# A change to a kernel

A Trainium2 kernel in raw Bass. Each change is traced through the code before it is run; then its result is given, and at the end why.

## The inputs

From the reference program:

~~~python
D_MODEL = 1024
BATCH = 1
SEQ = 512
DEPTH = 1
CHUNK = 64
N_MEM = 256
EPS = 1e-6
A_HEADS = 16
A_KV_HEADS = 2
A_HEAD_DIM = 64
A_GROUP = A_HEADS // A_KV_HEADS
WINDOW = 128
WIN_CHUNKS = WINDOW // CHUNK
KEY_SPAN = WIN_CHUNKS * CHUNK
REL_BUCKETS = 32
REL_MAX_DIST = WINDOW
X_HEADS = 4
X_HEAD_DIM = 128
POOL_WINDOWS = (2, 4, 8, 16)
POOL_GROUPS = len(POOL_WINDOWS)
POOL_GROUP_DIM = 128
POOL_WIDTH = POOL_GROUPS * POOL_GROUP_DIM
N_BRANCH = 3
D_FF = -(-8 * D_MODEL // 768) * 256
A_Q = A_HEADS * A_HEAD_DIM
A_KV = A_KV_HEADS * A_HEAD_DIM
X_Q = X_HEADS * X_HEAD_DIM
IN_COLS = A_Q + 2 * A_KV + X_Q + POOL_WIDTH + N_BRANCH * D_MODEL
kernel_name = "hybrid_swa_sink_pool_memxattn_block"
_drawn_inputs = setup_inputs
def setup_inputs(seed: int = 0) -> dict:
    key = jax.random.key(seed)
    ks = jax.random.split(key, 24)
    f32 = jnp.float32
    def nrm(k, shape, fan_in):
        return jax.random.normal(k, shape, f32) * (fan_in ** -0.5)
    def gain(k, shape):
        return jnp.ones(shape, f32) + 0.02 * jax.random.normal(k, shape, f32)
    L = DEPTH
    return {
        "x": jax.random.normal(ks[0], (BATCH, SEQ, D_MODEL), f32),
        "mem": jax.random.normal(ks[1], (BATCH, N_MEM, D_MODEL), f32),
        "norm_mix_pre": gain(ks[2], (L, D_MODEL)),
        "norm_mix_post": gain(ks[3], (L, D_MODEL)),
        "norm_mem": gain(ks[4], (L, D_MODEL)),
        "w_in": nrm(ks[5], (L, D_MODEL, IN_COLS), D_MODEL),
        "rel_bias": 0.1 * jax.random.normal(ks[6], (REL_BUCKETS, A_HEADS), f32),
        "attn_sinks": 0.5 * jax.random.normal(ks[7], (L, A_HEADS), f32),
        "w_mem_kv": nrm(ks[8], (L, D_MODEL, 2 * X_Q), D_MODEL),
        "w_pool_map": nrm(ks[9], (L, POOL_GROUPS, POOL_GROUP_DIM, POOL_GROUP_DIM), POOL_GROUP_DIM),
        "pool_scale": gain(ks[10], (L, POOL_WIDTH)),
        "w_branch_a": nrm(ks[11], (L, A_Q, D_MODEL), A_Q),
        "w_branch_x": nrm(ks[12], (L, X_Q, D_MODEL), X_Q),
        "w_branch_p": nrm(ks[13], (L, POOL_WIDTH, D_MODEL), POOL_WIDTH),
        "w_out": nrm(ks[14], (L, D_MODEL, D_MODEL), D_MODEL),
        "norm_ffn_pre": gain(ks[15], (L, D_MODEL)),
        "norm_ffn_post": gain(ks[16], (L, D_MODEL)),
        "w_ffn_gate": nrm(ks[17], (L, D_MODEL, D_FF), D_MODEL),
        "w_ffn_up": nrm(ks[18], (L, D_MODEL, D_FF), D_MODEL),
        "w_ffn_down": nrm(ks[19], (L, D_FF, D_MODEL), D_FF),
    }
def setup_inputs(seed=0):
    import zlib
    import numpy as np
    out = dict(_drawn_inputs(seed))
    spreads = {}
    factors = {'norm_mix_pre': 3.073,
     'norm_mix_post': 3.653,
     'norm_mem': 8.0,
     'rel_bias': 14.997,
     'attn_sinks': 64.0,
     'pool_scale': 9.841,
     'norm_ffn_pre': 3.447,
     'norm_ffn_post': 51.976}
    for name, (base, spread) in spreads.items():
        noise = np.random.default_rng([zlib.crc32(name.encode()), seed]).standard_normal(out[name].shape)
        drawn = base * np.exp(spread * noise) if base else spread * noise
        out[name] = __import__('jax').numpy.asarray(drawn.astype(out[name].dtype))
    for name, factor in factors.items():
        out[name] = (out[name] * factor).astype(out[name].dtype)
    return out
~~~

## The kernel

This version passes the check below. Parts that the changes do not touch are left out, as marked.

~~~python
import math
from contextlib import ExitStack
import numpy as np
import concourse.bass as bass
from concourse import mybir
F32 = mybir.dt.float32
F32R = mybir.dt.float32r
BF16 = mybir.dt.bfloat16
ALU = mybir.AluOpType
ACT = mybir.ActivationFunctionType
AX_X = mybir.AxisListType.X
P = 128
SEQ, D, N_MEM = 512, 1024, 256
TT, MT, KT = SEQ // P, N_MEM // P, D // P
CHUNK = 64
NC_ = SEQ // CHUNK
A_HEADS, HD, GROUPS = 16, 64, 2
KEYS = 2 * CHUNK
X_HEADS = 4
# ... lines 20 to 23 left out
EPS = 1e-6
# ... lines 25 to 30 left out
PIN_COL = QX_COL + X_HEADS * P
GATE_COL = PIN_COL + 4 * P
A_UNITS = GROUPS * NC_
X_UNITS = X_HEADS * 2
# ... lines 35 to 42 stand in the diff
    nb, n = REL_BUCKETS // 2, np.abs(rel)
    exact = nb // 2
    large = exact + (np.log(np.maximum(n, 1) / exact) / np.log(KEYS / exact) * (nb - exact)).astype(np.int32)
    ids = (rel > 0) * nb + np.where(n < exact, n, np.minimum(large, nb - 1))
# ... lines 47 to 53 stand in the diff
    steps += [[("pin", g)] for g in range(4)]
    def gates(jp):
        return [[("gate", 6 * jp + 2 * b + i)] for b in range(3) for i in range(2)]
    def merge(jp):
        a = [[("a", 2 * jp)], [("a", 2 * jp + 1)]]
# ... lines 59 to 64 stand in the diff
    n = len(steps)
    stream = [("step", s) for s in range(n)]
    for c, at in ((1, n - 2), (0, n - 6)):
        stream[at:at] = [("out", 2 * c), ("out", 2 * c + 1)]
    stream += [("out", k) for k in range(4, KT)]
# ... lines 70 to 76 stand in the diff
    NS = len(steps)
    tiles = [t for s in steps for t in s]
    tile_no = {t: n for n, t in enumerate(tiles)}
    step_end = np.cumsum([len(s) for s in steps]).tolist()
    at_stream = {g: n for n, g in enumerate(stream)}
    UNIT0 = steps.index([("q", 5)])
# ... lines 83 to 89 stand in the diff
    def row_bcast(v, n=D):
        return ap(v, 0, [[0, P], [1, n]])
    BASE = 16512
    def sb(name, kb, shape, dt=F32):
        return nc.alloc_sbuf_tensor_at(name, shape, dt, offset=BASE + int(kb * KB))
    raw = [sb(f"raw{i}", 8 * i, [P, 2, 1024]) for i in range(2)]
# ... lines 96 to 98 left out
    hT_hi, hT_lo = sb("hT_hi", 40, [P, KT, SEQ], F32R), sb("hT_lo", 56, [P, KT, SEQ], F32R)
    memT_hi, memT_lo = sb("memT_hi", 72, [P, KT, N_MEM], F32R), sb("memT_lo", 80, [P, KT, N_MEM], F32R)
    gates = sb("gates", 72, [P, 12, SEQ])
    k_dup = sb("k_dup", 96, [P, GROUPS, CHUNK + SEQ])
    v_c = sb("v_c", 100.5, [P, NC_, P])
    bias = sb("bias", 104.5, [P, GROUPS, 4, KEYS])
    mv = sb("mv", 108.5, [P, MT, X_HEADS, P])
    probs = [sb(f"probs{i}", 112.5 + 2 * i, [P, 4, P]) for i in range(2)]
    probsT = sb("probsT", 116.5, [P, 4, P])
    pooled = [sb(f"pooled{i}", 118.5 + 2.0625 * i, [P, PAD + SEQ]) for i in range(4)]
    vT = sb("vT", 118.5, [P, CHUNK + SEQ])
# ... lines 110 to 118 stand in the diff
    op_hi, op_lo = sb("op_hi", 176, [P, 4, SEQ], F32R), sb("op_lo", 184, [P, 4, SEQ], F32R)
    mvT = sb("mvT", 176, [P, X_HEADS, N_MEM])
# ... lines 121 to 124 left out
    mk = sb("mk", 200, [P, X_HEADS, N_MEM])
# ... lines 126 to 140 left out
    wd_hi = [sb(f"wd_hi{k}", a, [P, D], F32R) for k, a in enumerate(down_at)]
    wd_lo = [sb(f"wd_lo{k}", a + 4, [P, D], F32R) for k, a in enumerate(down_at)]
# ... lines 143 to 149 stand in the diff
        small_at[0] += 32 * math.ceil(4 * int(np.prod(shape[1:])) / 32) / KB
        return t
    sink = small("sink", [P, GROUPS, 4])
# ... lines 153 to 158 stand in the diff
    row_max = [small(f"row_max{i}", [P, 4]) for i in range(2)]
    neg_max = [small(f"neg_max{i}", [P, 4]) for i in range(2)]
    sink_gap = [small(f"sink_gap{i}", [P, 4]) for i in range(2)]
    row_sum = [small(f"row_sum{i}", [P, 4]) for i in range(2)]
    denom = [small(f"denom{i}", [P, 4]) for i in range(2)]
# ... lines 164 to 170 stand in the diff
        pair = [ctx.enter_context(nc.psum_tensor(f"pair{i}", [P, 2, SEQ], F32)) for i in range(4)]
        def bk(i):
            return pair[i // 2][:, i % 2, :]
        def row_bank(t, h):
            return bk(2 * PAIR_OF[t] + h)
        scores = pair[2]
# ... lines 177 to 183 stand in the diff
        rel_loaded, rel_built, rel_saved, bias_loaded = (sem(n) for n in ("rel_loaded", "rel_built", "rel_saved", "bias_loaded"))
        smalls_loaded = sem("smalls_loaded")
# ... lines 186 to 192 stand in the diff
        scores_full, scores_read, neg_max_ready, exps_done = (sem(n) for n in ("scores_full", "scores_read", "neg_max_ready", "exps_done"))
        probs_ready, probs_turned, probsT_ready = (sem(n) for n in ("probs_ready", "probs_turned", "probsT_ready"))
        o_full, o_hi_done, o_split = sem("o_full"), sem("o_hi_done"), sem("o_split")
        pool_diff_ready, map_hi_done = sem("pool_diff_ready"), sem("map_hi_done")
        sigmoid_ready, mixed_ready, mrg_hi_done, mrg_split = (sem(n) for n in ("sigmoid_ready", "mixed_ready", "mrg_hi_done", "mrg_split"))
        out_full, rows_gained, x1_ready = sem("out_full"), sem("rows_gained"), sem("x1_ready")
        ffn_full, silu_ready, prod_ready, f_hi_done, f_split = (sem(n) for n in ("ffn_full", "silu_ready", "prod_ready", "f_hi_done", "f_split"))
        down_used, down_full, result_ready, stored = (sem(n) for n in ("down_used", "down_full", "result_ready", "stored"))
# ... lines 201 to 205 left out
        def chunk_halves(first):
            kind, n = first
            if kind in ("out", "down"):
                w = w_out if kind == "out" else w_down
                return [w[P * (n + i):P * (n + i + 1), :] for i in range(2)]
            if kind == "ffn":
                v, col = (gate_v, up_v)[(n // 2) % 2], 2 * P * (n // 4)
            else:
                t, i = steps[n][0]
                if t == "p":
                    return [v[:, :, P * i:P * i + 2 * P] for v in (wp_v, wx_v)]
                if t == "mem":
                    v, col = w_mem_v, P * i
                elif t == "a":
                    v, col = wa_v, P * i
                elif t == "gate":
                    v, col = w_in_v, GATE_COL + D * (i % 6 // 2) + 2 * P * (i // 6)
                else:
                    v, col = w_in_v, {"k": K_COL, "q": 0, "qx": QX_COL, "pin": PIN_COL}[t] + P * i
            return [v[:, 4 * h:4 * h + 4, col:col + 2 * P] for h in range(2)]
        def raw_view(s):
            r = raw[s // 2 % 2]
            if stream[s][0] in ("out", "down"):
                return r[:, s % 2, :]
            return r[:, :, :].rearrange("p a (k c) -> p (a k) c", c=2 * P)[:, :, P * (s % 2):P * (s % 2) + P]
        def split_at(s):
            kind, n = stream[s]
            if kind == "step":
                return w_hi[n % 3][:, :, :], w_lo[n % 3][:, :, :]
            if kind == "ffn":
                return w_hi[n % 4][:, :, :], w_lo[n % 4][:, :, :]
            if kind == "out":
                return wo_hi[n][:, :], wo_lo[n][:, :]
            return wd_hi[n % ND][:, :], wd_lo[n % ND][:, :]
        def wait_split_free(eng, s):
            kind, n = stream[s]
            if kind == "step" and n >= 3:
                eng.wait_ge(tile_full, step_end[n - 3])
            elif kind == "out" and n < 4:
                eng.wait_ge(tile_full, tile_no[("gate", 23)] + 1)
            elif kind == "out":
                eng.wait_ge(tile_full, len(tiles))
                eng.wait_ge(mrg_split, KT)
            elif kind == "ffn" and n < 3:
                eng.wait_ge(tile_full, len(tiles))
            elif kind == "ffn" and n == 3:
                eng.wait_ge(out_full, TT)
            elif kind == "down" and n == 0:
                eng.wait_ge(rows_turned, E_V + 2 * TT)
            elif kind == "down" and n < 4:
                eng.wait_ge(ffn_full, 2 * FT - 4 + n)
            elif kind == "down" and n < ND:
# ... lines 258 to 266 stand in the diff
            eng.wait_ge(weights_hi, s + 1)
            hi, lo = split_at(s)
            eng.tensor_tensor(lo, raw_view(s), hi.bitcast(F32), ALU.subtract).then_inc(weights_split, 1)
# ... lines 270 to 275 left out
        def o_at(u, hi):
            kind, a, b = unit_of(u)
            if kind == "a":
                return (oa_hi if hi else oa_lo)[:, 4 * a:4 * a + 4, CHUNK * b:CHUNK * b + CHUNK]
            return (ox_hi if hi else ox_lo)[:, a, 2 * P * b:2 * P * b + 2 * P]
        def o_psum(u):
# ... lines 282 to 296 stand in the diff
            return t[:, bass.ds(n, 1), :].rearrange("p a b -> p (a b)")
        block = ctx.enter_context(nc.Block())
# ... lines 299 to 324 stand in the diff
            sp.dma_start(rel_dram, rel_row[:, :]).then_inc(rel_saved, 16)
            for i in range(4 * GROUPS):
                if i % 3 == 0:
                    load_chunk(6 + i // 3)
                if i == 0:
                    sp.wait_ge(rel_saved, 16)
# ... lines 331 to 338 left out
            sp.wait_ge(tile_full, len(tiles))
            for t in range(TT):
                sp.dma_start(x1[:, t, :], x[P * t:P * t + P, :]).then_inc(x_again[t], 16)
            sp.dma_start(g_post_b[:, :], row_bcast(g_mix_post)).then_inc(gain_loaded["post"], 16)
            sp.dma_start(g_ffn_pre_b[:, :], row_bcast(g_ffn_pre)).then_inc(gain_loaded["ffn_pre"], 16)
            for c in range(FFN0 // 2, FFN0 // 2 + 2):
                load_chunk(c)
            with sp.Fori(1, FT // 2) as f:
                for j, v in enumerate((gate_v, up_v)):
                    c = FFN0 // 2 + j
                    sp.wait_ge(weights_split, 2 * c - 2 + 4 * f)
                    for h in range(2):
                        sp.dma_start(raw[c % 2][:, h, :].rearrange("p (k n) -> p k n", k=4),
                                     v[:, 4 * h:4 * h + 4, bass.ds(2 * P * f, 2 * P)]).then_inc(raw_in[c % 2], 16)
            sp.wait_ge(x1_ready, TT)
            sp.dma_start(g_post_b[:, :], row_bcast(g_ffn_post)).then_inc(gain_loaded["ffn_post"], 16)
            for c in range(at_stream[("down", 0)] // 2, chunks):
                load_chunk(c)
            for t in range(TT):
                for h in range(2):
                    sp.wait_ge(result_ready, 2 * t + h + 1)
                    sp.dma_start(out[P * t:P * t + P, 512 * h:512 * h + 512], x1[:, t, 512 * h:512 * h + 512])\
                      .then_inc(stored, 16)
            sp.wait_ge(stored, 32 * TT)
# ... lines 363 to 369 stand in the diff
            pool.wait_ge(pool_chain, 1)
            pool.affine_select(out=ident[:, :], in_=ident[:, :], compare_op=ALU.not_equal, fill=1.0, base=0,
# ... lines 372 to 376 left out
            def link(ins):
                chain[0] += 1
                ins.then_inc(pool_chain, 1)
                pool.wait_ge(pool_chain, chain[0])
            def inverse_rms(n):
                c = norm_part[n]
                pool.wait_ge(squares_summed, c + 1)
                link(pool.tensor_scalar(meansq[:, n:n + 1], part_meansq[:, c:c + 1], 1.0, EPS, ALU.mult, ALU.add))
                if norm_parts[n] == 2:
                    pool.wait_ge(squares_summed, c + 2)
# ... lines 387 to 393 stand in the diff
                pool.memset(pooled[i][:, 0:PAD], 0.0).then_inc(pads_ready, 1)
            pool.wait_ge(pads_ready, 6)
            for g, w in enumerate(POOL_WINDOWS):
                src = pooled[g % 2]
                pool.wait_ge(tile_copied, copied_no[("pin", g)])
                if g >= 1:
                    pool.wait_ge(tile_full, tile_no[("map", g - 1)] + 1)
# ... lines 401 to 408 left out
                pool.tensor_tensor(diff[:, PAD:], diff[:, PAD:], src[:, PAD:], ALU.subtract).then_inc(pool_diff_ready, 1)
            for n in range(NORM_MIX, NORM_MIX + 3 * TT):
                inverse_rms(n)
        def diff_at(g):
# ... lines 413 to 418 stand in the diff
            act.activation(warm[:, :], minus_half[:, :], ACT.Square).then_inc(warmed, 1)
            def mean_square(src, n, scratch, h=0):
                c = norm_part[n] + h
                act.activation(scratch, src, ACT.Square, scale=1.0 / math.sqrt(D),
                               accum_out=part_meansq[:, c:c + 1]).then_inc(squares_summed, 1)
                act.wait_ge(squares_summed, c + 1)
            def turn_hi(e):
                act.wait_ge(rows_turned, e + 1)
                act.activation(turned_at(e, True), as4(bk(4 + e % 4)), ACT.Copy).then_inc(turned_hi, 1)
            def probsT_copy(u):
# ... lines 429 to 431 left out
                act.activation(probsT[:, :, :], as4(bk(6)), ACT.Copy).then_inc(probsT_ready, 1)
# ... lines 433 to 449 left out
            def o_hi(u):
                act.wait_ge(o_full, u + 1)
                act.activation(o_at(u, True), o_psum(u), ACT.Copy).then_inc(o_hi_done, 1)
            def take(t):
                kind, i = t
                n = tile_no[t]
# ... lines 456 to 463 stand in the diff
                        for half in range(2):
                            ins = act.activation(k_dup[64 * half:64 * half + 64, g, CHUNK:],
                                                 src[64 * g:64 * g + 64, :], ACT.Copy)
                    ins.then_inc(tile_copied, 1)
                elif kind == "v":
                    act.activation(vT[:, CHUNK:], src, ACT.Copy).then_inc(tile_copied, 1)
                elif kind == "q":
                    act.activation(q[:, i // 2, :, i % 2, :], src.rearrange("p (c t) -> p c t", c=NC_), ACT.Copy)\
                        .then_inc(tile_copied, 1)
                elif kind == "qx":
                    act.activation(qx[:, i, :], src, ACT.Copy).then_inc(tile_copied, 1)
                elif kind == "pin":
# ... lines 476 to 478 left out
                    act.activation(pooled[i % 2][:, PAD:], src, ACT.Copy).then_inc(tile_copied, 1)
                elif kind == "gate":
                    if i >= 12:
                        act.wait_ge(mrg_split, 2 * (i // 6) - 2)
                    act.activation(gates[:, i % 12, :], src, ACT.Copy).then_inc(tile_copied, 1)
                elif kind == "map":
                    act.activation(op_hi[:, i, :], src, ACT.Copy, scale=scale_p[:, i:i + 1]).then_inc(map_hi_done, 1)
            def sigmoids(j):
                for b in range(3):
                    i = 6 * (j // 2) + 2 * b + j % 2
                    act.wait_ge(tile_copied, copied_no[("gate", i)])
                    v = gates[:, i % 12, :]
                    act.activation(v, v, ACT.Sigmoid).then_inc(sigmoid_ready, 1)
            def merged_hi(j):
                act.wait_ge(mixed_ready, j + 1)
# ... lines 494 to 507 stand in the diff
            done = 2
            for s in range(NS):
# ... lines 510 to 520 left out
                    probsT_copy(u - 1)
                if s >= 1:
# ... lines 523 to 531 stand in the diff
                    exps(u)
                if steps[s][0][0] == "a":
                    sigmoids(steps[s][0][1])
# ... lines 535 to 590 left out
        def _(dve):
            chain = [0]
            def link(ins):
                chain[0] += 1
                ins.then_inc(vec_chain, 1)
                dve.wait_ge(vec_chain, chain[0])
            def norm_rows(dst, src, n, gain):
                dve.wait_ge(rstd_ready, n + 1)
                dve.scalar_tensor_tensor(out=dst, in0=src, scalar=rstd[:, n:n + 1], in1=gain, op0=ALU.mult,
                                         op1=ALU.mult).then_inc(rows_normed, 1)
            def turn_lo(e):
                dve.wait_ge(turned_hi, e + 1)
                dve.tensor_tensor(turned_at(e, False), as4(bk(4 + e % 4)), turned_at(e, True).bitcast(F32),
# ... lines 604 to 610 stand in the diff
                dve.wait_ge(scores_full, u + 1)
                if kind == "a":
# ... lines 613 to 620 left out
                    dve.scalar_tensor_tensor(out=pr[:, :, :].rearrange("p (a b) k -> p a b k", a=2),
# ... lines 622 to 624 left out
                                             op0=ALU.mult, op1=ALU.add).then_inc(scores_read, 1)
# ... lines 626 to 653 left out
            def map_lo(g):
                dve.wait_ge(map_hi_done, g + 1)
                dve.scalar_tensor_tensor(out=op_lo[:, g, :], in0=bk(tile_no[("map", g)] % 4), scalar=scale_p[:, g:g + 1],
                                         in1=op_hi[:, g, :].bitcast(F32), op0=ALU.mult, op1=ALU.subtract)\
                   .then_inc(tile_merged, 1)
            def merge(t):
# ... lines 660 to 663 left out
                dve.wait_ge(tile_full, n + 1)
# ... lines 665 to 667 left out
                dst = mixed[j % 2] if kind == "a" else part
                dve.tensor_tensor(dst[:, :], bk(n % 4), gate, ALU.mult).then_inc(tile_merged, 1)
                dve.wait_ge(tile_merged, merged_no[t])
                if kind != "a":
                    ins = dve.tensor_tensor(mixed[j % 2][:, :], mixed[j % 2][:, :], part[:, :], ALU.add)
# ... lines 673 to 676 left out
            def merged_lo(j):
                dve.wait_ge(mrg_hi_done, j + 1)
# ... lines 679 to 698 stand in the diff
            for s in range(NS):
# ... lines 700 to 706 left out
                if s - 1 == X_AFTER[-1]:
                    turned_x(TT - 1)
# ... lines 709 to 722 stand in the diff
                    dve.wait_ge(rel_loaded, 16)
                    ranges = bucket_ranges()
                    for n, (a, b, bucket) in enumerate(ranges):
# ... lines 726 to 729 left out
                if s == 11:
# ... lines 731 to 740 stand in the diff
                merge(t)
            for j in (KT - 2, KT - 1):
                merged_lo(j)
            def gained(t, h, n, number):
                dve.wait_ge(squares_summed, norm_part[n] + h + 1)
                dve.tensor_tensor(y[t % 2][:, 512 * h:512 * h + 512], row_bank(t, h),
                                  g_post_b[:, 512 * h:512 * h + 512], ALU.mult).then_inc(rows_gained, 1)
# ... lines 748 to 751 left out
            def h2_lo(t):
                for h in range(2):
                    dve.wait_ge(turned_hi, E_X + 2 * t + h + 1)
                    dst = (slice(None), slice(4 * h, 4 * h + 4), slice(P * t, P * t + P))
                    dve.tensor_tensor(h2T_lo[dst], as4(row_bank(t, h)), h2T_hi[dst].bitcast(F32), ALU.subtract)\
                       .then_inc(turned_split, 1)
# ... lines 758 to 808 left out
            for t in range(TT):
# ... lines 810 to 813 left out
                dve.wait_ge(rstd_ready, NORM_POST + t + 1)
                for h in range(2):
                    add_rows(t, NORM_POST + t, 512 * h, 512 * h + 512).then_inc(result_ready, 1)
        @block.tensor
        def _(pe):
# ... lines 819 to 825 left out
            def turn_to(dst, src):
                for i in range(4):
                    ins = pe.transpose(dst[:, P * i:P * i + P], src[:, P * i:P * i + P], ident[:, :])
# ... lines 829 to 835 stand in the diff
                kind, i = t
                n = tile_no[t]
                dst = bk(n % 4)
                if n >= 4:
                    before = tiles[n - 4]
                    if before in copied_no:
                        pe.wait_ge(tile_copied, copied_no[before])
                    else:
                        pe.wait_ge(tile_merged, merged_no[before])
                if kind == "map":
# ... lines 846 to 851 stand in the diff
                if s == 0:
                    pe.wait_ge(half_split, 1)
                else:
                    pe.wait_ge(weights_split, at_stream[("step", s)] + 1)
                if kind == "mem":
                    xhi, xlo, dst = memT_hi, memT_lo, dst[:, 0:N_MEM]
                elif kind in ("a", "p", "x"):
# ... lines 859 to 866 stand in the diff
                    pe.wait_ge(o_split, A_UNITS)
                if kind == "p":
                    pe.wait_ge(tile_merged, merged_no[("map", 3)])
                if kind == "x":
                    pe.wait_ge(o_split, UNITS)
# ... lines 872 to 880 stand in the diff
                        midway()
                ins.then_inc(tile_full, 1)
            def unit_scores(u):
# ... lines 884 to 886 left out
                else:
                    pe.wait_ge(turned_split, E_V)
                if kind == "a":
                    pe.wait_ge(tile_copied, copied_no[("q", 4 * a + 3)])
# ... lines 891 to 895 left out
                else:
                    pe.wait_ge(tile_copied, copied_no[("qx", a)])
# ... lines 898 to 901 left out
            def unit_turn(u):
# ... lines 903 to 905 left out
                for i in range(4):
                    dst = i if u < A_UNITS else 2 * (i % 2) + i // 2
                    ins = pe.transpose(bk(6)[:, P * dst:P * dst + P], probs[u % 2][:, i, :], ident[:, :])
                ins.then_inc(probs_turned, 1)
            def unit_out(u):
# ... lines 911 to 918 left out
                else:
                    for m in range(MT):
                        ins = pe.matmul(bk(7)[:, 0:2 * P], mv[:, m, a, :], probsT[:, 2 * m:2 * m + 2, :],
                                        start=(m == 0), stop=(m == MT - 1))
                ins.then_inc(o_full, 1)
            def warm_up(n, bank):
# ... lines 925 to 940 stand in the diff
                    unit_scores(u)
                midway = (lambda: unit_turn(u - 1)) if 0 <= u - 1 < UNITS else None
                for t in steps[s]:
# ... lines 944 to 946 left out
                    unit_out(u - 1)
# ... lines 948 to 954 stand in the diff
                        e = E_X + m
                        pe.wait_ge(turned_split, e - 3)
                        for h in range(X_HEADS):
                            ins = pe.transpose(bk(4 + e % 4)[:, P * h:P * h + P], mvT[:, h, P * m:P * m + P], ident[:, :])
                        ins.then_inc(rows_turned, 1)
                    for half in range(2):
                        e = E_MV + half
                        pe.wait_ge(turned_split, e - 3)
                        for i in range(4):
                            c = 4 * half + i
# ... lines 965 to 971 stand in the diff
                if t == 1:
                    pe.wait_ge(tile_merged, merged_no[tiles[-1]])
                for k in range(KT):
                    if t == 0:
                        pe.wait_ge(weights_split, at_stream[("out", k)] + 1)
# ... lines 977 to 1020 left out
            for t in range(TT):
                for h in range(2):
                    for k in range(FT - TAIL, FT):
                        if t == 0 and h == 0:
                            pe.wait_ge(weights_split, at_stream[("down", k)] + 1)
# ... lines 1026 to 1031 left out
def kernel(**inputs):
# ... lines 1033 to 1036 left out
    for name in _INS:
        a = np.ascontiguousarray(inputs[name])
        if name != "rel_bias":
            a = a[0]
        if name == "rel_bias":
# ... lines 1042 to 1047 stand in the diff
        arrays[f"in_{name}"] = a
        args.append(nc.dram_tensor(f"in_{name}", a.shape, mybir.dt.from_np(a.dtype), kind="ExternalInput").ap())
    result = nc.dram_tensor("result", (SEQ, D), F32, kind="ExternalOutput").ap()
# ... lines 1051 to 1053 left out
~~~

## The check

Each version is built for the chip and then run in the instruction-level simulator with its race detector on. The run must end, and the outputs must be finite and agree with the reference within bounds. A version can fail by a data race, a semaphore race, a deadlock, NaN or inf, wrong values, a read of memory that it has not written, or a refusal by the build. The simulator fills memory that was never written with NaN and refuses most reads of bytes that still belong to an earlier tile. The race detector takes semaphore waits and drains, with what follows from them, as order. Queue order serves between TensorE's matmuls and transposes, except in the row-tile case below; on another engine it does not order a compute instruction's write after an earlier compute instruction's read, whatever the distance. It also counts as data races, when nothing orders them, two engines on one PSUM bank and 32-partition quadrant, reads included; two matmuls from different row tiles of one tiling mode into one bank and quadrant; and two Pool instructions in which different Q7 cores both read or both write the same 16 partitions, the cores being counted from each operand's start partition. A wait on an engine's compute instruction covers its earlier compute instructions. Most reads of SBUF or PSUM bytes last written under another tensor's name are refused, padding included.

## Change 1, to the kernel above

~~~diff
--- before.py
+++ after.py
@@ -35,8 +35,9 @@
 UNITS = A_UNITS + X_UNITS
 KB = 1024
 PAIR_OF = (2, 0, 1, 3)
-WARM_UP = (30, 0, 3)
-X_AFTER = (2, 3, 5, 6)
+WARM_UP = (12, 28)
+X_AT = 2
+X_AFTER = (3, 4, 5, 6)
 TAIL = 8
 def bucket_ranges():
     rel = np.arange(-(KEYS - 1), CHUNK)[::-1]
@@ -47,7 +48,7 @@
     cuts = [0] + [i for i in range(1, len(ids)) if ids[i] != ids[i - 1]] + [len(ids)]
     return [(a, b, int(ids[a])) for a, b in zip(cuts, cuts[1:])]
 def plan():
-    steps = [[("mem", h)] for h in range(2 * X_HEADS)]
+    steps = [[("mem", h)] for h in (4, 5, 6, 7, 0, 1, 2, 3)]
     steps += [[("k", 0)], [("v", 0)]]
     steps += [[("q", j)] for j in range(8)]
     steps += [[("qx", h)] for h in range(X_HEADS)]
@@ -59,6 +60,8 @@
         return a + [[("p", j), ("x", j)] for j in (2 * jp, 2 * jp + 1)]
     steps += gates(0) + gates(1)
     steps += merge(0) + gates(2) + merge(1) + gates(3) + merge(2) + merge(3)
+    steps[2].append(("mem_sum", 0))
+    steps[4].append(("mem_scale", 0))
     first = steps.index([("pin", 0)])
     for g in range(4):
         steps[first + 3 + 2 * g].append(("map", g))
@@ -70,7 +73,7 @@
     stream += [("ffn", e) for e in range(2 * FT)]
     stream += [("down", k) for k in range(FT)]
     return steps, stream
-def encoder_block(nc, x, mem, g_mix_pre, g_mix_post, g_mem, w_in, rel_bias, sinks, w_mem_kv, w_pool_map,
+def encoder_block(nc, x, mem_t, g_mix_pre, g_mix_post, g_mem, w_in, rel_bias, sinks, w_mem_kv, w_pool_map,
                   pool_scale, w_branch_a, w_branch_x, w_branch_p, w_out, g_ffn_pre, g_ffn_post,
                   w_gate, w_up, w_down, out):
     steps, stream = plan()
@@ -83,7 +86,8 @@
     copied_kinds = ("mem", "k", "v", "q", "qx", "pin", "gate")
     copied_no, merged_no = {}, {}
     for t in tiles:
-        d = copied_no if t[0] in copied_kinds else merged_no
+        by_act = t[0] in copied_kinds and not (t[0] == "mem" and t[1] < X_HEADS)
+        d = copied_no if by_act else merged_no
         d[t] = len(d) + 1
     def ap(t, offset, pattern):
         return bass.AP(t.tensor, t.offset + offset, pattern)
@@ -110,9 +114,11 @@
     mrg_hi, mrg_lo = sb("mrg_hi", 96, [P, KT, SEQ], F32R), sb("mrg_lo", 112, [P, KT, SEQ], F32R)
     oa_hi, oa_lo = sb("oa_hi", 128, [P, 8, SEQ], F32R), sb("oa_lo", 144, [P, 8, SEQ], F32R)
     x_in = sb("x_in", 128, [P, TT, D])
-    mem_in = sb("mem_in", 144, [P, MT, D])
+    memT_in = sb("memT_in", 144, [P, KT, N_MEM])
     square0 = sb("square0", 152, [P, D])
-    g_mem_b = sb("g_mem_b", 156, [P, D])
+    mem_sq = sb("mem_sq", 160, [P, KT, N_MEM])
+    diag = sb("diag", 168, [P, MT, P])
+    mem_scale = sb("mem_scale", 169, [P, N_MEM])
     q = sb("q", 160, [P, 4, NC_, 2, CHUNK])
     g_mix_pre_b = sb("g_mix_pre_b", 172, [P, D])
     ox_hi, ox_lo = sb("ox_hi", 160, [P, 4, SEQ], F32R), sb("ox_lo", 168, [P, 4, SEQ], F32R)
@@ -143,7 +149,7 @@
     w_map = sb("w_map", 204, [P, 4, P])
     square1 = sb("square1", 204, [P, D], BF16)
     ident = sb("ident", 206, [P, P])
-    gain_row, ones_row = sb("gain_row", 188, [1, D]), sb("ones_row", 196, [1, P])
+    gain_row, ones = sb("gain_row", 188, [1, D]), sb("ones", 196, [P, P])
     small_at = [206.5]
     def small(name, shape):
         t = sb(name, small_at[0], shape)
@@ -153,6 +159,7 @@
     scale_p = small("scale_p", [P, 4])
     inv_count = small("inv_count", [P, PAD])
     minus_half, warm = small("minus_half", [P, 1]), small("warm", [P, 1])
+    inv_d, g_mem_c = small("inv_d", [P, 1]), small("g_mem_c", [P, KT])
     part_meansq = small("part_meansq", [P, 26])
     meansq = small("meansq", [P, 20])
     rstd = small("rstd", [P, 20])
@@ -164,7 +171,7 @@
     inv_denom = [small(f"inv_denom{i}", [P, 4]) for i in range(2)]
     assert small_at[0] <= 207.8
     rel_dram = nc.dram_tensor("rel_scratch", [A_HEADS, 192], F32, kind="Internal").ap()
-    NORM_MEM, NORM_X, NORM_MIX, NORM_POST = 0, MT, MT + TT, MT + 3 * TT
+    NORM_X, NORM_MIX, NORM_POST, NORM_MEM = 0, TT, 3 * TT, 4 * TT
     norm_parts = [1] * NORM_MIX + [2, 1] * TT + [2] * TT
     norm_part = [sum(norm_parts[:n]) for n in range(len(norm_parts))]
     with ExitStack() as ctx:
@@ -177,7 +184,7 @@
         def sem(name):
             return ctx.enter_context(nc.semaphore(name))
         raw_in = [sem(f"raw_in{i}") for i in range(2)]
-        mem_loaded = [sem(f"mem_loaded{i}") for i in range(MT)]
+        mem_loaded = [sem(f"mem_loaded{i}") for i in range(2)]
         x_loaded = [sem(f"x_loaded{i}") for i in range(TT)]
         x_again = [sem(f"x_again{i}") for i in range(TT)]
         gain_loaded = {n: sem(f"gain_{n}") for n in ("mem", "pre", "post", "ffn_pre", "ffn_post")}
@@ -186,7 +193,10 @@
         consts_ready, pads_ready, warmed = sem("consts_ready"), sem("pads_ready"), sem("warmed")
         ones_ready, gain_spread, gain_copied = sem("ones_ready"), sem("gain_spread"), sem("gain_copied")
         pool_chain, vec_chain = sem("pool_chain"), sem("vec_chain")
-        weights_hi, weights_split, half_split = sem("weights_hi"), sem("weights_split"), sem("half_split")
+        weights_hi, weights_split = sem("weights_hi"), sem("weights_split")
+        half_in, half_hi, half_split = sem("half_in"), sem("half_hi"), sem("half_split")
+        mem_hi_done, mem_split = sem("mem_hi_done"), sem("mem_split")
+        mem_summed, mem_rstd_ready, diag_ready = (sem(n) for n in ("mem_summed", "mem_rstd_ready", "diag_ready"))
         squares_summed, rstd_ready = sem("squares_summed"), sem("rstd_ready")
         rows_normed, rows_turned, turned_hi, turned_split = (sem(n) for n in ("rows_normed", "rows_turned", "turned_hi", "turned_split"))
         tile_full, tile_copied, tile_merged = sem("tile_full"), sem("tile_copied"), sem("tile_merged")
@@ -258,9 +268,11 @@
                 eng.wait_ge(ffn_full, 2 * FT)
             elif kind == "down":
                 eng.wait_ge(down_used, n - ND + 1)
+        def raw_count(c):
+            return 32 * (c // 2 + 1) - (16 if c % 2 == 0 else 0)
         def split_hi(eng, s):
             if s % 2 == 0:
-                eng.wait_ge(raw_in[s // 2 % 2], 32 * (s // 4 + 1))
+                eng.wait_ge(raw_in[s // 2 % 2], raw_count(s // 2))
             wait_split_free(eng, s)
             eng.activation(split_at(s)[0], raw_view(s), ACT.Copy).then_inc(weights_hi, 1)
         def split_lo(eng, s):
@@ -282,15 +294,14 @@
             v = bk(7)[:, 0:2 * P]
             return v.rearrange("p (j q) -> p j q", j=4) if u < A_UNITS else v
         def turned_at(e, hi):
-            t, h = (e // 2, e % 2) if e < 2 * MT else (e // 2 - MT, e % 2)
-            dst = ((memT_hi, memT_lo) if e < 2 * MT else (hT_hi, hT_lo))[0 if hi else 1]
-            return dst[:, 4 * h:4 * h + 4, P * t:P * t + P]
+            t, h = e // 2, e % 2
+            return (hT_hi if hi else hT_lo)[:, 4 * h:4 * h + 4, P * t:P * t + P]
         def as4(v):
             return v.rearrange("p (j q) -> p j q", j=4)
-        E_MEM, E_X = 2 * MT, 2 * MT + 2 * TT
+        E_X = 2 * TT
         E_MV, E_V = E_X + 2, E_X + 4
         FFN0 = at_stream[("ffn", 0)]
-        RAW_FFN = [32 * ((FFN0 + 4 + 2 * h) // 4 + 1) for h in range(2)]
+        RAW_FFN = [raw_count((FFN0 + 4 + 2 * h) // 2) for h in range(2)]
         def ffn_raw(i):
             return raw_view(FFN0 + i)
         def f_tile(t, n):
@@ -299,26 +310,32 @@
         @block.sync
         def _(sp):
             chunks = len(stream) // 2
+            def load_half(c, h, signal):
+                src, dst = chunk_halves(stream[2 * c])[h], raw[c % 2][:, h, :]
+                if len(src.shape) == 3:
+                    dst = dst.rearrange("p (k n) -> p k n", k=4)
+                sp.dma_start(dst, src).then_inc(signal, 16)
             def load_chunk(c):
                 if c >= 2:
                     sp.wait_ge(weights_split, 2 * c - 2)
-                for h, src in enumerate(chunk_halves(stream[2 * c])):
-                    dst = raw[c % 2][:, h, :]
-                    if len(src.shape) == 3:
-                        dst = dst.rearrange("p (k n) -> p k n", k=4)
-                    sp.dma_start(dst, src).then_inc(raw_in[c % 2], 16)
-            for m in range(MT):
-                sp.dma_start(mem_in[:, m, :], mem[P * m:P * m + P, :]).then_inc(mem_loaded[m], 16)
-            sp.dma_start(g_mem_b[:, :], row_bcast(g_mem)).then_inc(gain_loaded["mem"], 16)
-            load_chunk(0)
+                for h in range(2):
+                    load_half(c, h, raw_in[c % 2])
+            def load_x(t):
+                sp.dma_start(x_in[:, t, :], x[P * t:P * t + P, :]).then_inc(x_loaded[t], 16)
+            for h, signal in enumerate((half_in, raw_in[0])):
+                sp.dma_start(memT_in[:, 4 * h:4 * h + 4, :], mem_t[:, 4 * h:4 * h + 4, :]).then_inc(mem_loaded[h], 16)
+                load_half(0, h, signal)
             load_chunk(1)
-            for t in range(TT):
-                sp.dma_start(x_in[:, t, :], x[P * t:P * t + P, :]).then_inc(x_loaded[t], 16)
+            load_x(0)
+            load_x(1)
+            load_chunk(2)
+            load_x(2)
+            load_x(3)
             for half in range(2):
                 sp.dma_start(sink[64 * half:64 * half + 64, :, :], ap(sinks, 8 * half, [[0, 64], [4, 2], [1, 4]]))\
                   .then_inc(smalls_loaded, 16)
             sp.dma_start(scale_p[:, :], pool_scale).then_inc(smalls_loaded, 16)
-            for c in range(2, 6):
+            for c in range(3, 6):
                 load_chunk(c)
             sp.dma_start(w_map[:, :, :], w_pool_map.rearrange("g c d -> c g d")).then_inc(smalls_loaded, 16)
             sp.wait_ge(rel_built, 1)
@@ -363,7 +380,8 @@
         @block.gpsimd
         def _(pool):
             pool.memset(ident[:, :], 0.0).then_inc(pool_chain, 1)
-            pool.memset(ones_row[:, :], 1.0).then_inc(ones_ready, 1)
+            pool.memset(ones[:, :], 1.0).then_inc(ones_ready, 1)
+            pool.memset(inv_d[:, :], 1.0 / D).then_inc(ones_ready, 1)
             pool.memset(minus_half[:, :], -0.5).then_inc(consts_ready, 1)
             for i in range(PAD):
                 pool.memset(inv_count[:, i:i + 1], 1.0 / (i + 1)).then_inc(consts_ready, 1)
@@ -387,7 +405,25 @@
                     link(pool.tensor_tensor(meansq[:, n:n + 1], meansq[:, n:n + 1], part_meansq[:, c + 1:c + 2], ALU.add))
                 pool.tensor_tensor(rstd[:, n:n + 1], meansq[:, n:n + 1], minus_half[:, :], ALU.pow)\
                     .then_inc(rstd_ready, 1)
-            for n in range(MT + TT):
+            def mem_sum_of_squares():
+                for h in range(2):
+                    pool.wait_ge(mem_loaded[h], 16)
+                    v = memT_in[:, 4 * h:4 * h + 4, :]
+                    link(pool.tensor_tensor(mem_sq[:, 4 * h:4 * h + 4, :], v, v, ALU.mult))
+                for n in (4, 2, 1):
+                    ins = pool.tensor_tensor(mem_sq[:, 0:n, :], mem_sq[:, 0:n, :], mem_sq[:, n:2 * n, :], ALU.add)
+                    if n > 1:
+                        link(ins)
+                    else:
+                        ins.then_inc(mem_summed, 1)
+            mem_sum_of_squares()
+            for n in range(TT):
+                if n == 2:
+                    pool.wait_ge(tile_merged, merged_no[("mem_sum", 0)])
+                    for m in range(MT):
+                        c = NORM_MEM + m
+                        pool.tensor_tensor(rstd[:, c:c + 1], meansq[:, c:c + 1], minus_half[:, :], ALU.pow)\
+                            .then_inc(mem_rstd_ready, 1)
                 inverse_rms(n)
             pool.wait_ge(rows_turned, E_V)
             for i in range(4):
@@ -413,6 +449,7 @@
             return pooled[2 + (g + 1) % 2]
         @block.scalar
         def _(act):
+            act.dma_start(g_mem_c[:, :], g_mem).then_inc(gain_loaded["mem"], 16)
             act.dma_start(gain_row[:, :], ap(g_mix_pre, 0, [[D, 1], [1, D]])).then_inc(gain_loaded["pre"], 16)
             act.dma_start(relT[:, :], rel_bias).then_inc(rel_loaded, 16)
             act.wait_ge(consts_ready, 1)
@@ -456,8 +493,7 @@
                 src = bk(n % 4)
                 act.wait_ge(tile_full, n + 1)
                 if kind == "mem":
-                    dst = mk[:, i, :] if i < X_HEADS else mvT[:, i - X_HEADS, :]
-                    act.activation(dst, src[:, 0:N_MEM], ACT.Copy).then_inc(tile_copied, 1)
+                    act.activation(mvT[:, i - X_HEADS, :], src[:, 0:N_MEM], ACT.Copy).then_inc(tile_copied, 1)
                 elif kind == "k":
                     act.wait_ge(pads_ready, 2)
                     for g in range(GROUPS):
@@ -494,14 +530,17 @@
                 act.activation(mrg_hi[:, j, :], mixed[j % 2][:, :], ACT.Copy).then_inc(mrg_hi_done, 1)
             def turned_x(t):
                 for h in range(2):
-                    turn_hi(E_MEM + 2 * t + h)
-            for m in range(MT):
-                act.wait_ge(mem_loaded[m], 16)
-                mean_square(mem_in[:, m, :], NORM_MEM + m, square0[:, :])
-            for m in range(MT):
-                for h in range(2):
-                    turn_hi(2 * m + h)
-                split_hi(act, m)
+                    turn_hi(2 * t + h)
+            act.wait_ge(gain_loaded["mem"], 16)
+            for h, (loaded, n, done_hi) in enumerate(((half_in, 16, half_hi), (raw_in[0], 16, weights_hi))):
+                act.wait_ge(mem_loaded[h], 16)
+                for k in range(4 * h, 4 * h + 4):
+                    act.activation(memT_hi[:, k, :], memT_in[:, k, :], ACT.Copy, scale=g_mem_c[:, k:k + 1])\
+                       .then_inc(mem_hi_done, 1)
+                act.wait_ge(loaded, n)
+                ks = slice(4 * h, 4 * h + 4)
+                act.activation(split_at(0)[0][:, ks, :], raw_view(0)[:, ks, :], ACT.Copy).then_inc(done_hi, 1)
+            split_hi(act, 1)
             act.wait_ge(gain_spread, 2)
             act.activation(g_mix_pre_b[:, :], pair[1][:, :, :].rearrange("p a b -> p (a b)"), ACT.Copy)\
                .then_inc(gain_copied, 1)
@@ -523,9 +562,10 @@
                     for t in steps[s - 1]:
                         if t in copied_no or t[0] == "map":
                             take(t)
-                if s < TT:
-                    act.wait_ge(x_loaded[s], 16)
-                    mean_square(x_in[:, s, :], NORM_X + s, square0[:, :])
+                if X_AT <= s < X_AT + TT:
+                    t = s - X_AT
+                    act.wait_ge(x_loaded[t], 16)
+                    mean_square(x_in[:, t, :], NORM_X + t, square0[:, :])
                 if s - 1 in X_AFTER[:-1]:
                     turned_x(X_AFTER.index(s - 1))
                 if 0 <= u < UNITS:
@@ -604,7 +644,7 @@
                                   ALU.subtract).then_inc(turned_split, 1)
             def turned_x(t):
                 for h in range(2):
-                    turn_lo(E_MEM + 2 * t + h)
+                    turn_lo(2 * t + h)
             def maxima(u):
                 kind, a, b = unit_of(u)
                 pr, mx = probs[u % 2], row_max[u % 2]
@@ -679,20 +719,37 @@
                 dve.tensor_tensor(mrg_lo[:, j, :], mixed[j % 2][:, :], mrg_hi[:, j, :].bitcast(F32), ALU.subtract)\
                    .then_inc(mrg_split, 1)
                 dve.wait_ge(mrg_split, j + 1)
+            def mem_evicted(t):
+                kind, i = t
+                n = tile_no[t]
+                src = bk(n % 4)
+                dve.wait_ge(tile_full, n + 1)
+                if kind == "mem_sum":
+                    c = NORM_MEM
+                    dve.tensor_scalar(meansq[:, c:c + MT], src[:, 0:MT], 1.0, EPS, ALU.mult, ALU.add)\
+                       .then_inc(tile_merged, 1)
+                elif kind == "mem_scale":
+                    dve.tensor_copy(mem_scale[:, :], src[:, 0:N_MEM]).then_inc(tile_merged, 1)
+                    dve.wait_ge(tile_merged, merged_no[t])
+                else:
+                    dve.tensor_tensor(mk[:, i, :], src[:, 0:N_MEM], mem_scale[:, :], ALU.mult).then_inc(tile_merged, 1)
+            def mem_diagonal():
+                for m in range(MT):
+                    dve.wait_ge(mem_rstd_ready, m + 1)
+                    dve.tensor_scalar(diag[:, m, :], ident[:, :], rstd[:, NORM_MEM + m:NORM_MEM + m + 1], None, ALU.mult)\
+                       .then_inc(diag_ready, 1)
             dve.wait_ge(gain_loaded["mem"], 16)
-            for m in range(MT):
-                norm_rows(mem_in[:, m, :], mem_in[:, m, :], NORM_MEM + m, g_mem_b[:, :])
-            turn_lo(0)
-            turn_lo(1)
-            dve.wait_ge(weights_hi, 1)
             hi, lo = split_at(0)
-            for h, signal in enumerate((half_split, weights_split)):
-                if h == 1:
-                    turn_lo(2)
+            for h, (hi_done, signal) in enumerate(((half_hi, half_split), (weights_hi, weights_split))):
+                for k in range(4 * h, 4 * h + 4):
+                    dve.wait_ge(mem_hi_done, k + 1)
+                    dve.scalar_tensor_tensor(out=memT_lo[:, k, :], in0=memT_in[:, k, :], scalar=g_mem_c[:, k:k + 1],
+                                             in1=memT_hi[:, k, :].bitcast(F32), op0=ALU.mult, op1=ALU.subtract)\
+                       .then_inc(mem_split, 1)
+                dve.wait_ge(hi_done, 1)
                 ks = slice(4 * h, 4 * h + 4)
                 dve.tensor_tensor(lo[:, ks, :], raw_view(0)[:, ks, :], hi[:, ks, :].bitcast(F32), ALU.subtract)\
                    .then_inc(signal, 1)
-            turn_lo(3)
             split_lo(dve, 1)
             dve.wait_ge(gain_copied, 1)
             done = 2
@@ -709,14 +766,19 @@
                 while done < stream_upto(s):
                     split_lo(dve, done)
                     done += 1
-                if s < TT:
-                    norm_rows(x_in[:, s, :], x_in[:, s, :], NORM_X + s, g_mix_pre_b[:, :])
+                if X_AT <= s < X_AT + TT:
+                    t = s - X_AT
+                    norm_rows(x_in[:, t, :], x_in[:, t, :], NORM_X + t, g_mix_pre_b[:, :])
                 if s >= 1:
-                    for t in steps[s - 1]:
+                    for t in sorted(steps[s - 1], key=lambda t: t[0] != "mem_scale"):
                         if t[0] == "map":
                             map_lo(t[1])
                         elif t[0] in "axp":
                             merge(t)
+                        elif t in merged_no:
+                            mem_evicted(t)
+                if s == 4:
+                    mem_diagonal()
                 if s - 1 in X_AFTER[:-1]:
                     turned_x(X_AFTER.index(s - 1))
                 if s == X_AFTER[-1] + 1:
@@ -731,10 +793,12 @@
                     for e in range(E_X, E_V):
                         dve.wait_ge(rows_turned, e + 1)
                         if e < E_MV:
-                            dst = mv[:, e - E_X, :, :]
+                            c = NORM_MEM + e - E_X
+                            ins = dve.tensor_scalar(mv[:, e - E_X, :, :], as4(bk(4 + e % 4)), rstd[:, c:c + 1], None,
+                                                    ALU.mult)
                         else:
-                            dst = v_c[:, 4 * (e - E_MV):4 * (e - E_MV) + 4, :]
-                        dve.tensor_copy(dst, as4(bk(4 + e % 4))).then_inc(turned_split, 1)
+                            ins = dve.tensor_copy(v_c[:, 4 * (e - E_MV):4 * (e - E_MV) + 4, :], as4(bk(4 + e % 4)))
+                        ins.then_inc(turned_split, 1)
                 if 0 <= u < UNITS:
                     normalise(u)
             for t in steps[NS - 1]:
@@ -829,7 +893,7 @@
                 ins.then_inc(rows_turned, 1)
             def turn_rows(src, e):
                 pe.wait_ge(rows_normed, e // 2 + 1)
-                if E_MEM <= e:
+                if e >= 4:
                     pe.wait_ge(turned_split, e - 3)
                 turn_to(bk(4 + e % 4), src)
             def tile(t, s, midway=None):
@@ -846,6 +910,18 @@
                     pe.wait_ge(pool_diff_ready, i + 1)
                     pe.matmul(dst, w_map[:, i, :], diff_at(i)[:, PAD:], start=True, stop=True).then_inc(tile_full, 1)
                     return
+                if kind == "mem_sum":
+                    pe.wait_ge(mem_summed, 1)
+                    for m in range(MT):
+                        ins = pe.matmul(dst[:, m:m + 1], mem_sq[:, 0, P * m:P * m + P], inv_d[:, :], start=True, stop=True)
+                    ins.then_inc(tile_full, 1)
+                    return
+                if kind == "mem_scale":
+                    pe.wait_ge(diag_ready, MT)
+                    for m in range(MT):
+                        ins = pe.matmul(dst[:, P * m:P * m + P], ones[:, :], diag[:, m, :], start=True, stop=True)
+                    ins.then_inc(tile_full, 1)
+                    return
                 whi, wlo = w_hi[s % 3], w_lo[s % 3]
                 if s == 2:
                     pe.wait_ge(gain_copied, 1)
@@ -859,8 +935,6 @@
                     xhi, xlo = {"a": (oa_hi, oa_lo), "p": (op_hi, op_lo), "x": (ox_hi, ox_lo)}[kind]
                 else:
                     xhi, xlo = hT_hi, hT_lo
-                if s == 0:
-                    pe.wait_ge(turned_split, E_MEM - 1)
                 if kind == "k":
                     pe.wait_ge(turned_split, E_X)
                 if kind == "a":
@@ -872,9 +946,10 @@
                 ks = {"p": range(4), "x": range(4, 8)}.get(kind, range(8))
                 for k in ks:
                     kx = k - 4 if kind == "x" else k
+                    if s == 0:
+                        pe.wait_ge(mem_split, k + 1)
                     if s == 0 and k == 4:
                         pe.wait_ge(weights_split, 1)
-                        pe.wait_ge(turned_split, E_MEM)
                     ins = three(dst, whi[:, k, :], wlo[:, k, :], xhi[:, kx, :], xlo[:, kx, :],
                                 k == ks[0], k == ks[-1])
                     if midway and k == ks[len(ks) // 2 - 1]:
@@ -925,16 +1000,13 @@
                 for _ in range(n):
                     pe.transpose(bk(bank)[:, 0:P], ident[:, :], ident[:, :])
             pe.wait_ge(consts_ready, PAD + 2)
-            for m in range(MT):
-                warm_up(WARM_UP[m], 7)
-                for h in range(2):
-                    turn_rows(mem_in[:, m, 512 * h:512 * h + 512], 2 * m + h)
-            pe.wait_ge(ones_ready, 1)
+            warm_up(WARM_UP[0], 7)
+            pe.wait_ge(ones_ready, 2)
             pe.wait_ge(gain_loaded["pre"], 16)
             for h in range(2):
-                pe.matmul(bk(2 + h), ones_row[:, :], gain_row[:, 512 * h:512 * h + 512], start=True, stop=True)\
+                pe.matmul(bk(2 + h), ones[0:1, :], gain_row[:, 512 * h:512 * h + 512], start=True, stop=True)\
                   .then_inc(gain_spread, 1)
-                warm_up(WARM_UP[MT], 1)
+            warm_up(WARM_UP[1], 7)
             for s in range(NS):
                 u = s - UNIT0
                 if 0 <= u < UNITS:
@@ -948,7 +1020,7 @@
                 if s in X_AFTER:
                     t = X_AFTER.index(s)
                     for h in range(2):
-                        turn_rows(x_in[:, t, 512 * h:512 * h + 512], E_MEM + 2 * t + h)
+                        turn_rows(x_in[:, t, 512 * h:512 * h + 512], 2 * t + h)
                 if s == 10:
                     pe.wait_ge(tile_copied, copied_no[("v", 0)])
                     for m in range(MT):
@@ -965,7 +1037,7 @@
                             ins = pe.transpose(bk(4 + e % 4)[:, P * i:P * i + P], vT[:, CHUNK * c:CHUNK * c + P], ident[:, :])
                         ins.then_inc(rows_turned, 1)
             def turn_h2(t):
-                pe.wait_ge(rows_normed, MT + TT + t + 1)
+                pe.wait_ge(rows_normed, TT + t + 1)
                 for h in range(2):
                     turn_to(row_bank(t, h), y[t % 2][:, 512 * h:512 * h + 512])
             for t in range(TT):
@@ -1042,6 +1114,10 @@
             a = a.T
         elif name == "pool_scale":
             a = a.reshape(4, P).T
+        elif name == "mem":
+            a = a.T.reshape(KT, P, N_MEM).transpose(1, 0, 2)
+        elif name == "norm_mem":
+            a = a.reshape(KT, P).T
         elif name == "attn_sinks":
             a = a.reshape(GROUPS, 2, 2, 2).transpose(2, 0, 3, 1)
         a = np.ascontiguousarray(a)
~~~

### Trace

1. Hunks in order.
   - Constants: `WARM_UP`, `X_AT = 2`, `X_AFTER = (3, 4, 5, 6)`.
   - `plan`: mem steps run in order 4,5,6,7,0,1,2,3. `mem_sum` is appended to step 2 and `mem_scale` to step 4.
   - `copied_no`/`merged_no`: mem 0 to 3 move to `merged_no`.
   - SBUF: `memT_in` 144, `mem_sq` 160, `diag` 168, `mem_scale` 169, `ones` 196 on 128 partitions; smalls `inv_d`, `g_mem_c`.
   - Norm numbering: `NORM_X` 0, `NORM_MEM` 16.
   - Semaphores: `half_in`, `half_hi`, `mem_hi_done`, `mem_split`, `mem_summed`, `mem_rstd_ready`, `diag_ready`.
   - `raw_count`, `turned_at`, `E_X = 8`, `RAW_FFN`.
   - SP: load order by halves, x loads shifted.
   - Pool: `mem_sum_of_squares`, the pow for the two mem columns.
   - ACT: `g_mem_c` DMA, scaled `memT_hi`, no mk eviction.
   - DVE: `memT_lo`, `mem_evicted`, `mem_diagonal`, a sorted loop over the step's tiles, scaled `mv`.
   - PE: `mem_sum` and `mem_scale` matmuls, per-k `mem_split` wait, warm-up.
   - Host: `mem` and `norm_mem` layouts.

2. Space. `memT_in` is 8·256·4 = 8 KiB, 144 to 152, below `square0`. `mem_sq` covers 160 to 168, `diag` 168 to 169, `mem_scale` 169 to 170; `g_mix_pre_b` begins at 172. The smalls, with PAD = 16 (2112/4 − 512), total 32+32+64+32+32+32+32+128+96+96 + 12·32 = 960 bytes, so 206.5 + 0.9375 = 207.44 ≤ 207.8. `meansq` and `rstd` have 20 columns and 16, 17 are free. This closes.

3. Raw counts. Chunk 0 puts half 0 on `half_in` and half 1 on `raw_in[0]`, so `raw_in[0]` reads 16 after chunk 0 and 48 after chunk 2; `raw_count(0)` = 16, `raw_count(2)` = 48, `raw_count(1)` = 32. Chunk 2 is held by `sp.wait_ge(weights_split, 2 * c - 2)` = 2, after DVE has finished both splits of chunk 0. The x2 and x3 loads sit behind that wait, and nothing before `weights_split` 2 needs x. Closed.

4. Start of the mem path. ACT waits `gain_loaded["mem"]`, `mem_loaded[h]`, then writes `memT_hi[:, k, :]`; DVE waits `mem_hi_done` k+1 and writes `memT_lo`; PE at s = 0 waits `mem_split` k+1. Host layouts agree: `mem` becomes [p, k, n] and the gain [p, k], both with feature 128k+p. Closed.

5. Tile numbers by hand. Steps 0 to 7 give tiles: mem4 = 0, mem5 = 1, mem6 = 2, mem_sum = 3, mem7 = 4, mem0 = 5, mem_scale = 6, mem1 = 7, mem2 = 8, mem3 = 9. Step 4 is `[("mem", 0), ("mem_scale", 0)]`, because `steps[4].append(("mem_scale", 0))` puts mem_scale second.
   The loop `for t in tiles: ... d[t] = len(d) + 1` gives `merged_no`: mem_sum 1, mem0 2, mem_scale 3, mem1 4, mem2 5, mem3 6. The map and merge tiles come later in `tiles`, so they add nothing before.

6. mem_sum. Pool squares, folds 8 slices with a link before each dependent add, and signals `mem_summed`. PE writes columns 0 and 1 of bank 3. That bank held half the gain spread, and the `gain_copied` wait in mem6, earlier in the same step, covers it. DVE at s = 3 handles `steps[2]`: mem_sum goes to `mem_evicted`, `tile_merged` becomes 1. Pool waits `merged_no[("mem_sum", 0)]` = 1 and raises the two columns to −0.5. Closed.

7. Does step 4 reach mem_scale? At s = 4, DVE runs `norm_rows` for t = 2. It needs Pool's n = 2, which follows the mem columns, and ACT's mean square of x2, which follows mem7. Then `mem_diagonal` fills `diag`. PE computes mem0 in bank 1 after mem5 was copied, then mem_scale in bank 2 after mem6 was copied. The value of `stream_upto` is left out, so how far the splits run ahead here is not asserted.

8. DVE at s = 5, with `tile_merged` = 1. The loop is `for t in sorted(steps[s - 1], key=lambda t: t[0] != "mem_scale")`. The key is False for mem_scale and True for mem0, so mem_scale comes first. It waits `tile_full` 7, then issues `dve.tensor_copy(mem_scale[:, :], src[:, 0:N_MEM]).then_inc(tile_merged, 1)`, which takes the semaphore to 2. The next instruction is `dve.wait_ge(tile_merged, merged_no[t])`, and step 5 gave `merged_no[("mem_scale", 0)]` = 3.

9. Can anything else supply the third increment? The printed increments of `tile_merged` are in `map_lo`, `merge` and `mem_evicted`, all on DVE. The one meant to be number 2 is mem0's `dve.tensor_tensor(mk[:, i, :], ...)`, which stands after the wait in DVE's own stream. Other engines only wait on this semaphore in the printed lines. The first map tile is merged at a much later step, also on DVE. DVE therefore stops at 2 waiting for 3, on every schedule.
   The rest follows: split_lo for later steps never runs, `weights_split` stalls, PE and SP stop behind it.

10. Could the numbering be saved by the execution order? Numbers follow `tiles` order (mem0 before mem_scale), while execution reverses just this pair. Without the wait, the final counts would still agree: PE's mem1 (tile 7) waits tile 3's number 1, mem3 (tile 9) waits mem0's number 2, and k0 (tile 10) waits 3. The explicit DVE wait on 3 is what cannot be met.

11. Remaining places. rows numbering: x gives `rows_normed` 1 to 4 and h2 waits TT+t+1, consistent. The transpose wait for e ≥ 4 is `turned_split` e−3, which frees bank 4+e%4. q's later overwrite of `mem_scale` at 169 comes with q4, after PE's q1 waited mem3. `mv` scaled by `rstd[:, 16 + m]` gives the right row factor. `ones` is memset on all partitions and waited as `ones_ready` 2. No earlier race or bad value shows before step 8.

12. Weighing. One certain fault: the reversed eviction order at step 4 against numbers assigned in tile order. DVE waits for `tile_merged` 3 with only 2 increments possible, the missing one being queued behind its own wait. Nothing found precedes it. The forecast is a hang.

Verdict before the run: it deadlocks (chance of passing: 3 in 100).

### Result

The version deadlocked.

~~~text
DeadlockException: Deadlock detected!
simulate(): machine quiescent with 20 timeline(s) still parked — deadlock:
  core 0 I-1546: parked on SemWait { wait: SyncWait { sync_type: semaphore, id: 148, ant_name: Some("tile_merged"), wait_mode: sem_ge_imm, wait_value: Some(3), wait_reg: None }, receive_overhead_ns: 11 }
  core 0 I-205: parked on SemWait { wait: SyncWait { sync_type: semaphore, id: 118, ant_name: Some("rel_built"), wait_mode: sem_ge_imm, wait_value: Some(1), wait_reg: None }, receive_overhead_ns: 0 }
  core 0 I-2807: parked on SemWait { wait: SyncWait { sync_type: semaphore, id: 145, ant_name: Some("turned_split"), wait_mode: sem_ge_imm, wait_value: Some(3), wait_reg: None }, receive_overhead_ns: 29 }
  core 0 I-468: parked on SemWait { wait: SyncWait { sync_type: semaphore, id: 143, ant_name: Some("rows_turned"), wait_mode: sem_ge_imm, wait_value: Some(12), wait_reg: None }, receive_overhead_ns: 35 }
[cut]
~~~

## Trying a fix

Steps 8 and 9 found this: I-1546 is DVE's wait for `tile_merged` 3 after the mem_scale copy, with mem0's increment behind it. `merged_no` has to follow eviction order. `chunk_halves` reads `steps[n][0]`, so mem0 must stay first in step 4.

~~~diff
--- before.py
+++ after.py
@@ -86,5 +86,5 @@
     copied_kinds = ("mem", "k", "v", "q", "qx", "pin", "gate")
     copied_no, merged_no = {}, {}
-    for t in tiles:
+    for t in [t for s in steps for t in sorted(s, key=lambda t: t[0] != "mem_scale")]:
         by_act = t[0] in copied_kinds and not (t[0] == "mem" and t[1] < X_HEADS)
         d = copied_no if by_act else merged_no
~~~

The sort gives mem_scale number 2 and mem0 number 3, the order in which DVE evicts them; every other number stays. PE's mem3 then waits 3 for bank 1 and k0 waits 2 for bank 2, both correct. Tile numbers and weight chunks are untouched. The remaining risk is a second fault that the hang hid, in the left-out address uses at 196 or in the raw counts of the FFN loop. Chance of passing: 85 in 100.

The patched version passed the check.

The run bears out that eviction-order numbers let DVE go on, and that neither doubt in the forecast, the uses at 196 and the raw counts, fails the check; it was not run on a chip. The patch cures the fault: it adds no wait and keeps mem_scale first, so it gives up no part of the change. The sort key now stands in two places, which have to be kept alike. No further place needs mending in the printed lines.

## Why change 1 failed

The rule comes from the code: a numbered wait stands for its own tile only if the engine increments in the order in which the numbers were given. Before the change no mem tile was in `merged_no`, and DVE walked `steps[s - 1]` in plan order, the order of `for t in tiles`.

A chip would hang too, by the code: the increment sits behind its own wait. Not run there.

The trace in hindsight. Steps 5 and 8 decided it and hold. Step 9's tail is false: "`weights_split` stalls, PE and SP stop behind it". The message has `turned_split` ≥ 3, which fits PE's `e - 3` for e = 6, and `rel_built` ≥ 1, which is SP's wait after `load_chunk(5)`; that load needed `weights_split` 8. Both are owed by DVE work behind the parked wait, `turned_x(1)` and the bias build. Step 10 stops short: with the old numbers and no wait, the increment of mem_scale's copy could meet mem3's wait for 2 before mem0 is read from bank 1, and only PE's earlier waits for `turned_split` 3 and 4, at e = 6 and e = 7 in step 6, would keep mem3 behind that read, since DVE meets them in `turned_x(1)` after the evictions. Without the wait, mem0's read of `mem_scale` would also stand unordered after the copy that writes it (neither was run). The patched version has mem3 wait for 3 and keeps DVE's own wait. The recounts of 960 bytes, tile numbers and raw counts hold. Step 7 leaves `stream_upto` open; the park at 3 shows that DVE reached s = 5.

To carry over. When a change reorders the work of one engine inside a step, recheck that semaphore numbers are handed out in that same order, above all where the engine waits on its own number.
